# A change to a kernel

A Trainium2 kernel in raw Bass for eight cores. Each change is traced through the code before it is run; then its result is given, and at the end why.

## The inputs

From the reference program:

~~~python
D_MODEL = 1024
BATCH = 1
SEQ = 1024
DEPTH = 1
DEC_BATCH = 8
DEC_SEQ = 8
PAST_LEN = 8192
PAGE_SIZE = 128
D_MIX = D_MODEL
GLA_WIDTH = D_MIX // 2
RG_WIDTH = D_MIX - GLA_WIDTH
N_GLA_HEADS = 4
GLA_DV = GLA_WIDTH // N_GLA_HEADS
GLA_DK = GLA_DV // 2
GLA_QK = N_GLA_HEADS * GLA_DK
GATE_RANK = 16
GATE_TAU = 16.0
GLA_CHUNK = 64
RG_BLOCKS = 8
RG_BLOCK_W = RG_WIDTH // RG_BLOCKS
RG_C = 8.0
CONV_W = 4
D_FF = -(-8 * D_MODEL // (3 * 256)) * 256
DN_ALPHA = (2.0 * DEPTH) ** 0.25
DN_BETA = (8.0 * DEPTH) ** -0.25
LN_EPS = 1e-5
RMS_EPS = 1e-6
IN_SIZES = (GLA_QK, GLA_QK, GLA_WIDTH, GLA_WIDTH, GATE_RANK, RG_WIDTH, RG_WIDTH)
D_IN = sum(IN_SIZES)
IN_SPLITS = tuple(int(s) for s in np.cumsum(IN_SIZES)[:-1])
kernel_name = "hymba_gla_rglru_deepnorm_step"
~~~

The reference program's inputs, by name, type and shape, before any split over the cores:

~~~text
x_prompt: float32 [1, 1024, 1024]
x_sample: float32 [8, 8, 1024]
state_gla: float32 [1, 8, 4, 64, 128]
state_rglru: float32 [1, 8, 512]
state_conv: float32 [1, 8, 3, 512]
w_in: float32 [1, 1024, 2576]
gla_w_gate: float32 [1, 16, 256]
gla_b_gate: float32 [1, 256]
gla_norm_g: float32 [1, 128]
rg_conv_w: float32 [1, 4, 512]
rg_conv_b: float32 [1, 512]
rg_w_a: float32 [1, 8, 64, 64]
rg_b_a: float32 [1, 512]
rg_w_x: float32 [1, 8, 64, 64]
rg_b_x: float32 [1, 512]
rg_lambda: float32 [1, 512]
w_out: float32 [1, 1024, 1024]
ln1_g: float32 [1, 1024]
ln1_b: float32 [1, 1024]
ffn_w_gate: float32 [1, 1024, 2816]
ffn_w_up: float32 [1, 1024, 2816]
ffn_w_down: float32 [1, 2816, 1024]
ln2_g: float32 [1, 1024]
ln2_b: float32 [1, 1024]
~~~

## The kernel

This version passes the check below. Parts that the changes do not touch are left out, as marked.

~~~python
from contextlib import ExitStack
import numpy as np
import concourse.bass as bass
from concourse import mybir
F32 = mybir.dt.float32
F32R = mybir.dt.float32r
ACT = mybir.ActivationFunctionType
ALU = mybir.AluOpType
CORES = 8
P = 128
D = 1024
KC = D // P
SEQ = 1024
LS = 8
OWN = SEQ // CORES
PRE = SEQ - OWN
W = OWN + LS
T = PRE + W
NCH = 3
CN = T // NCH
F = 2816
NF = F // P
DK, DV, CHUNK, RANK = 64, 128, 64, 16
ZP = 2 * RANK
ZR = NCH * ZP
HIST = 3
XR_N = HIST + SEQ + HIST + LS
XR_W = XR_N + XR_N % 2 + 1
XW = XR_W - HIST
G_CUTS = [0, 346, 692, XW]
# ... lines 31 to 33 left out
NT = PRE // P
ALPHA = 2.0 ** 0.25
LN_EPS, RMS_EPS = 1e-5, 1e-6
GELU_A, GELU_S = 0.044715, 0.7978845608028654
C_Q, C_K, C_V, C_G, C_Z, C_XR, C_GR = 0, 256, 512, 1024, 1536, 1552, 2064
BLK = 16
N_OWN = 14
B_WO = N_OWN * KC
B_GU = B_WO + KC * KC
B_DN = B_GU + NF * 2 * KC
N_PIECES = (B_DN + KC * NF) // BLK
P_WO, P_GU, P_DN = B_WO // BLK, B_GU // BLK, B_DN // BLK
SLOTS = 8
KEY_TILES, XR_TILES = [3, 4], [0, 1, 2, 5]
N_WT = len(KEY_TILES + XR_TILES)
N_TILES = N_WT + NT
RING = 3
RING_TILES = [*range(N_WT + 2), N_TILES - 1]
COLUMN_TILES = [n for n in range(N_TILES) if n not in RING_TILES]
(PA_CW, PA_CB, PA_BA, PA_BX, PA_LAM, PA_BG, PA_GN, PA_L1G, PA_L1B, PA_L2G, PA_L2B, PA_H0, PA_HIST,
 PA_N) = np.cumsum([0, 16, 4, 4, 4, 4, 2, 1, KC, KC, KC, KC, 4, 12]).tolist()
RG_C, GLA_C = range(4, 8), range(0, 4)
WO = ([(d, c) for d in range(3) for c in RG_C] + [(d, c) for d in range(3) for c in GLA_C]
      + [(d, c) for d in range(3, KC) for c in (*RG_C, *GLA_C)])
WO_BANKS = (3, 6, 7)
LN_M = 4
LN_CEN = [(4, 5), (0, 2), (2, 4), (5, 6), (6, 7), (7, 8)]
assert LN_M == 4
LN_EARLY = 4
LN_ACT = 6
LN_ORDER = [c for part in LN_CEN for c in range(*part)]
SHIFT_BANK = 1
X_CUTS = [8, 4, 4]
N_WARM = 12
UNITS = [(t, k) for k in range(NCH) for t in (0, 1)] + [(t, k) for t in range(2, N_WT) for k in range(NCH)]
KD_BANKS = [6, 7, 4, 5, 6, 7, 6]
Z_AT, LOWRANK_AT, GATES_AT = 8, 9, [7, 11, 15]
Z_BANK = (Z_AT + 2) % 4
M_BANKS = [(len(UNITS) + i) % 4 for i in range(4)]
KEYS_READ = UNITS.index((KEY_TILES[-1], NCH - 1)) + 1
LOG_EXP, TANH_EXP, SQRT, SILU_TANH = (
    "natural_log_exp_and_others", "exp_and_others", "sqrt_and_others", "silu_and_others")
class Steps:
    def __init__(self, eng, sem):
        self.eng, self.sem, self.n = eng, sem, 0
    def __call__(self, ins):
        ins.then_inc(self.sem, 1)
        self.n += 1
        self.eng.wait_ge(self.sem, self.n)
def build(nc, xt, xn, xo, zw_in, wt, stream, par_in, gw_in, wgate_in, mask_in, state_in,
          y_out, st_out_d, sp_out, ss_out):
    with ExitStack() as ctx:
        BASE, END = 16512, 229344
        room = [BASE]
        def at(name, shape, offset, dt=F32):
            return nc.alloc_sbuf_tensor_at(name, shape, dt, offset=offset)
        def size(shape):
            return -(-4 * int(np.prod(shape[1:])) // 32) * 32
        def region(nbytes):
            o = room[0]
            room[0] += -(-nbytes // 32) * 32
            assert room[0] <= END, room[0] - END
            return o
        def new(name, shape, dt=F32):
            return at(name, shape, region(size(shape)), dt)
        class Pack:
            def __init__(self, offset, nbytes):
                self.o, self.end = offset, offset + nbytes
            def __call__(self, name, shape, dt=F32):
                out = at(name, shape, self.o, dt)
                self.o += size(shape)
                assert self.o <= self.end, (name, self.o - self.end)
                return out
        def sem(name):
            return ctx.enter_context(nc.semaphore(name))
        R_X = region(2 * KC * T * 4)
        CHUNK_AT = [R_X + 2 * (NCH - 1 - k) * KC * CN * 4 for k in range(NCH)]
        x_raw = [at(f"x_raw{k}", [P, KC, CN], CHUNK_AT[k]) for k in range(NCH)]
        xl = [at(f"xl{k}", [P, KC, CN], CHUNK_AT[k], F32R) for k in range(NCH)]
        xh = [at(f"xh{k}", [P, KC, CN], CHUNK_AT[k] + KC * CN * 4, F32R) for k in range(NCH)]
        slot = [at(f"slot{s}", [P, BLK, P], R_X + s * BLK * P * 4) for s in range(SLOTS)]
        assert SLOTS * BLK * P * 4 <= 2 * KC * T * 4
        COLUMN_SLOTS = [SLOTS - 2, SLOTS - 1, SLOTS - 4, SLOTS - 3]
        assert R_X + (SLOTS - 2) * BLK * P * 4 >= CHUNK_AT[0] and R_X + (SLOTS - 4) * BLK * P * 4 >= CHUNK_AT[1]
        x_own = new("x_own", [P, KC, W])
        R_RING = region(RING * 8192)
# ... lines 120 to 126 left out
        z_w = new("z_w", [P, KC, ZP])
        xr = new("xr", [P, 4, XR_W])
        R_RG = region(8 * size([P, XW]))
# ... lines 130 to 142 left out
        first, corr = late("first", [P, 2, W]), late("corr", [P, 2, 2])
        R_CUM = region(max(size([P, 2, T]), 2 * size([P, XW])))
        cum = at("cum", [P, 2, T], R_CUM)
        R_KEY = region(size([P, 2, T]))
        key = at("key", [P, 2, T], R_KEY)
        kdt_h = at("kdt_h", [P, NT, 2 * P], R_KEY, F32R)
        R_SOFT = region(size([P, 2, T]))
# ... lines 150 to 152 left out
        R_Z = region(2 * size([P, T]))
        z, m01 = at("z", [ZR, CN], R_Z), at("m01", [P, T], R_Z + size([P, T]))
        kdt_l = at("kdt_l", [P, NT, 2 * P], R_Z, F32R)
        R_HS = region(size([P, XW]))
        hs = at("hs", [P, XW], R_HS)
        xz = [t1[1], t2[1], tn[1], soft[:, 0, :], soft[:, 1, :], cum[:, 0, :], cum[:, 1, :], hs]
# ... lines 159 to 180 left out
        e0, e1, e2, e3 = (new(n, [P, 4]) for n in ("e0", "e1", "e2", "e3"))
        be = new("be", [P, 2])
        def pa(a, n):
            return par[:, a:a + n]
        cw = pa(PA_CW, 16).rearrange("p (j c) -> p j c", j=4)
        hba, hbx, kp, kn = (pk[:, j, :] for j in range(4))
        ps = [ctx.enter_context(nc.psum_tensor(f"ps{b}", [P, 512], F32)) for b in range(8)]
        z_loaded, par_loaded, gw_loaded, mask_loaded = (
            sem(n) for n in ("z_loaded", "par_loaded", "gw_loaded", "mask_loaded"))
        wgate_loaded, xo_loaded, state_loaded = sem("wgate_loaded"), sem("xo_loaded"), sem("state_loaded")
        head_loaded = [[sem(f"head_loaded{n}_{i}") for i in range(2)] for n in range(2)]
        head_high, head_low = ([sem(f"{name}{n}") for n in range(2)] for name in ("head_high", "head_low"))
        x_loaded = [sem(f"x_loaded{i}") for i in range(sum(X_CUTS))]
        tile_loaded = [sem(f"tile_loaded{b}") for b in range(len(tile_at))]
        piece_loaded = [sem(f"piece_loaded{s}") for s in range(SLOTS)]
        stored = sem("stored")
        ones_made, ident_made, consts_made = sem("ones_made"), sem("ident_made"), sem("consts_made")
        xz_loaded = [sem(f"xz_loaded{c}") for c in range(KC)]
        x_high, x_low, tile_high, tile_low = (sem(n) for n in ("x_high", "x_low", "tile_high", "tile_low"))
        z_done, z_read = sem("z_done"), sem("z_read")
        proj_done, proj_read, lowrank_done, lowrank_read = (
            sem(n) for n in ("proj_done", "proj_read", "lowrank_done", "lowrank_read"))
        abs_ready, exp_done, soft_ready, cum_ready, ex_ready, kd_ready, be_ready = (
            sem(n) for n in ("abs_ready", "exp_done", "soft_ready", "cum_ready", "ex_ready", "kd_ready", "be_ready"))
        lam_ready, pk_ready = sem("lam_ready"), sem("pk_ready")
# ... lines 206 to 227 left out
        def bc(x, n):
            return x.rearrange("p (o w) -> p o w", o=1).broadcast_to([P, n, W])
        HEADS = [slice(0, 2), slice(2, 5), slice(5, KC)]
        def pair_banks(j, u):
            return ((u + 1) % 4, (u + 2) % 4) if j == 0 else (2 + 2 * j, 3 + 2 * j)
        def gate_banks(c, j):
            return pair_banks(j, GATES_AT[c]) if c < 3 else ((4, 5), (6, 7), (4, 5))[j]
        def tile_slot(n):
            return RING_TILES.index(n) % RING if n in RING_TILES else RING + COLUMN_TILES.index(n)
        X_PARTS = [(k, slice(c, c + KC // X_CUTS[k])) for k in range(NCH) for c in range(0, KC, KC // X_CUTS[k])]
        X_FIRST = [(k, c.start) for k, c in X_PARTS]
        block = ctx.enter_context(nc.Block())
        @block.sync
        def _(sp):
            def x_part(i):
                k, c = X_PARTS[i]
                sp.dma_start(x_raw[k][:, c, :], xt[k][:, c, :]).then_inc(x_loaded[i], 16)
            def tile(n):
                if n in RING_TILES:
                    m = RING_TILES.index(n) - RING
                    if m >= 0:
                        sp.wait_ge(proj_done, UNITS.index((m, NCH - 1)) + 1)
                else:
                    sp.wait_ge(proj_done, UNITS.index((N_WT - 1, COLUMN_TILES.index(n) // 2)) + 1)
                src = wt[n] if n < N_WT else xn[n - N_WT].rearrange("p (c n) -> p c n", c=KC)
                b = tile_slot(n)
                sp.dma_start(raw[b][:, :, :], src).then_inc(tile_loaded[b], 16)
            def piece(n):
                if n in COLUMN_SLOTS:
                    sp.wait_ge(m_done, COLUMN_TILES[COLUMN_SLOTS.index(n)] - N_WT + 1)
                if n >= SLOTS:
                    m = n - SLOTS
                    if m < P_WO:
                        sp.wait_ge(own_done, 2 * m + 2)
                    elif m < P_GU:
                        sp.wait_ge(wo_done, WO[(m - P_WO) * BLK + BLK - 1][0] + 1)
                    elif m < P_DN:
                        sp.wait_ge(up_done, m - P_GU + 1)
                    else:
                        sp.wait_ge(down_used, m - P_DN + 1)
                sp.dma_start(slot[n % SLOTS][:, :, :], stream[n]).then_inc(piece_loaded[n % SLOTS], 16)
            def head(n, i):
                sp.dma_start(raw[n][:, HEADS[i], :], wt[n][:, HEADS[i], :]).then_inc(
                    head_loaded[n][i] if i < 2 else tile_loaded[n], 16)
            head(0, 0)
            x_part(0)
            x_part(1)
            head(1, 0)
            head(0, 1)
            x_part(2)
            x_part(3)
            head(1, 1)
            x_part(4)
            head(0, 2)
            x_part(5)
            head(1, 2)
            for i in range(6, X_CUTS[0]):
                x_part(i)
            sp.dma_start(par[:, :], par_in).then_inc(par_loaded, 16)
            for i in range(X_CUTS[0], len(X_PARTS)):
                x_part(i)
            tile(2)
            sp.dma_start(gw[:, :, :], gw_in).then_inc(gw_loaded, 16)
            sp.dma_start(z_w[:, :, :], zw_in).then_inc(z_loaded, 16)
            sp.dma_start(wgate[:, :, :], wgate_in).then_inc(wgate_loaded, 16)
            for c in range(KC):
                sp.dma_start(xz[c][:, 0:T].rearrange("p (k n) -> p k n", k=NCH), xt[:, :, c, :].rearrange("k p n -> p k n")
                             ).then_inc(xz_loaded[c], 16)
            tile(3)
            sp.dma_start(mask[:, :], mask_in.broadcast_to([P, XW])).then_inc(mask_loaded, 16)
            sp.dma_start(x_own[:, :, :], xo).then_inc(xo_loaded, 16)
            sp.dma_start(s_s[:, :, :], state_in).then_inc(state_loaded, 16)
            for n in range(RING + 1, N_TILES):
                tile(n)
            sp.wait_ge(proj_done, len(UNITS))
            for n in range(N_PIECES):
                piece(n)
# ... lines 305 to 316 left out
        def _(pool):
            step = Steps(pool, pool_step)
            pool.memset(ones_dv[:, :], 1.0 / DV).then_inc(ones_made, 1)
            step(pool.memset(m01[:, :], 1.0))
            pool.memset(m01[:, PRE:PRE + OWN:CHUNK], 0.0)
            pool.memset(m01[:, PRE + OWN:PRE + OWN + 1], 0.0)
            pool.memset(m01[:, 0:1], 0.0)
            pool.wait_ge(par_loaded, 16)
            pool.memset(xr[:, :, 0:HIST], 0.0)
            pool.memset(xr[:, :, XR_N:XR_W], 0.0)
            pool.tensor_copy(xr[:, :, HIST + SEQ:HIST + SEQ + HIST],
                             pa(PA_HIST, 12).rearrange("p (c w) -> p c w", c=4))
            pool.memset(eps[:, :], RMS_EPS)
            pool.memset(ln_eps[:, :], LN_EPS)
            pool.memset(ones_d[:, :], 1.0 / D).then_inc(consts_made, 1)
            step(pool.memset(ident[:, :], 1.0))
            pool.affine_select(out=ident[:, :], in_=ident[:, :], compare_op=ALU.is_equal, fill=0.0, base=0,
                               pattern=[[-1, P]], channel_multiplier=1).then_inc(ident_made, 1)
            step(pool.memset(causal[:, :], 1.0))
            pool.affine_select(out=causal[:, :], in_=causal[:, :], compare_op=ALU.is_ge, fill=0.0, base=0,
                               pattern=[[1, P]], channel_multiplier=-1).then_inc(ident_made, 1)
            pool.wait_ge(gates_done, 4 * NCH)
            pool.memset(sc[:, :, :], 0.0).then_inc(sc_cleared, 1)
            for i in range(2):
                n = len(LN_CEN) * i
                pool.wait_ge(r_ready, LN_M * i + 2)
                step(pool.tensor_tensor(part_sum[:, :], res[:, 0, :], res[:, 1, :], ALU.add))
                pool.wait_ge(r_ready, LN_M * i + 3)
                pool.tensor_tensor(part_sum[:, :], part_sum[:, :], res[:, 2, :], ALU.add).then_inc(mean_part, 1)
                pool.wait_ge(sqr_ready, n + 3)
                step(pool.tensor_tensor(sqr[:, 0:2, :], sqr[:, 0:2, :], sqr[:, 2:4, :], ALU.add))
                step(pool.tensor_tensor(sqr[:, 0, :], sqr[:, 0, :], sqr[:, 1, :], ALU.add))
                step(pool.tensor_tensor(sqr[:, 0, :], sqr[:, 0, :], sqr[:, 4, :], ALU.add))
                pool.wait_ge(sqr_ready, n + 4)
                pool.tensor_tensor(sqr[:, 0, :], sqr[:, 0, :], sqr[:, 5, :], ALU.add).then_inc(var_part, 1)
        @block.tensor
        def _(pe):
            pe.wait_ge(ones_made, 1)
            def keep_warm(n):
                for i in range(n):
                    pe.matmul(ps[7][:, 0:P], ones_dv[:, :], ones_dv[:, :], start=True, stop=True)
            keep_warm(N_WARM)
            def unit(u):
                t, k = UNITS[u]
                if u >= 4:
                    pe.wait_ge(proj_read, u - 3)
                if u - 1 == LOWRANK_AT:
                    pe.wait_ge(lowrank_read, 2)
                if u - 1 in GATES_AT:
                    pe.wait_ge(gates_read, NCH * GATES_AT.index(u - 1) + 1)
                if k == 0:
                    pe.wait_ge(tile_low, t + 1)
                for c in range(KC):
                    ins = products(u, c)
                ins.then_inc(proj_done, 1)
            def low_rank_in():
                pe.wait_ge(z_loaded, 16)
                pe.wait_ge(proj_read, Z_AT - 1)
                for c in range(KC):
                    pe.wait_ge(xz_loaded[c], 16)
                    for k in range(NCH):
                        r = slice(ZP * k, ZP * k + ZP)
                        ins = pe.matmul(ps[Z_BANK][r, 0:CN], z_w[:, c, :], xz[c][:, k * CN:(k + 1) * CN], start=(c == 0),
                                        stop=(c == KC - 1))
                ins.then_inc(z_done, 1)
            def products(u, c):
                t, k = UNITS[u]
                out, b = ps[u % 4][:, 0:CN], t % RING
                pe.matmul(out, hi[b][:, c, :], xh[k][:, c, :], start=(c == 0), stop=False)
                pe.matmul(out, hi[b][:, c, :], xl[k][:, c, :], start=False, stop=False)
                return pe.matmul(out, lo[b][:, c, :], xh[k][:, c, :], start=False, stop=(c == KC - 1))
            def start_units():
                def x_ready(c):
                    pe.wait_ge(x_low, c + 1)
                def head_ready(n, i):
                    if i < 2:
                        pe.wait_ge(head_low[n], i + 1)
                    else:
                        pe.wait_ge(tile_low, n + 1)
                head_ready(0, 0)
                for c in range(0, 2):
                    x_ready(c)
                    products(0, c)
                head_ready(1, 0)
                for c in range(0, 2):
                    products(1, c)
                head_ready(0, 1)
                for c in range(2, 4):
                    x_ready(c)
                    products(0, c)
                head_ready(1, 1)
                for c in range(2, 4):
                    products(1, c)
                x_ready(4)
                products(0, 4)
                products(1, 4)
                head_ready(0, 2)
                x_ready(5)
                products(0, 5)
                head_ready(1, 2)
                products(1, 5)
                for c in range(6, KC):
                    x_ready(c)
                    first, second = products(0, c), products(1, c)
                first.then_inc(proj_done, 1)
                second.then_inc(proj_done, 1)
            def chunk_unit(k):
                u = UNITS.index((0, k))
                if u >= 4:
                    pe.wait_ge(proj_read, u - 3)
                for c in range(KC):
                    if (k, c) in X_FIRST:
                        pe.wait_ge(x_low, X_FIRST.index((k, c)) + 1)
                    ins = products(u, c)
                ins.then_inc(proj_done, 1)
            def lowrank():
                pe.wait_ge(wgate_loaded, 16)
                pe.wait_ge(z_read, 1)
                pe.wait_ge(gates_read, NCH)
                pe.wait_ge(proj_read, LOWRANK_AT - 1)
                for p in range(2):
                    for k in range(NCH):
                        r = slice(ZP * k, ZP * k + RANK)
                        ins = pe.matmul(ps[pair_banks(k, LOWRANK_AT)[p]][:, 0:CN], wgate[r, p, :], z[r, :],
                                        start=True, stop=True)
                    ins.then_inc(lowrank_done, 1)
# ... lines 443 to 465 left out
            def turn_kd(t):
                if t == 0:
                    pe.wait_ge(ident_made, 1)
                    pe.wait_ge(kd_ready, 1)
                    pe.wait_ge(gates_read, 3 * NCH)
                if t >= 4:
                    pe.wait_ge(kdt_low, KD_BANKS.index(KD_BANKS[t]) + 1 if t < 6 else 5)
                for p in range(2):
                    ins = pe.transpose(ps[KD_BANKS[t]][:, p * P:(p + 1) * P], kd[:, p, t * P:(t + 1) * P], ident[:, :])
                ins.then_inc(kd_turned, 1)
            def state_products(t, pairs):
                b = tile_slot(N_WT + t)
                pe.wait_ge(kdt_low, t + 1)
                pe.wait_ge(tile_low, N_WT + t + 1)
                for i in pairs:
                    bank = M_BANKS[i]
                    if t == 0:
                        pe.wait_ge(proj_read, len(UNITS) - 3 + i)
                    for q in range(2):
                        d = 2 * i + q
# ... lines 486 to 491 left out
                if t < NT - 1:
                    ins.then_inc(m_done, 1)
            start_units()
            chunk_unit(1)
            unit(3)
            chunk_unit(2)
            for u in range(5, len(UNITS)):
                if u == Z_AT:
                    low_rank_in()
                if u == LOWRANK_AT:
# ... lines 502 to 521 left out
            def weight(b):
                n = b // BLK
                if b % BLK == 0:
                    pe.wait_ge(piece_loaded[n % SLOTS], 16 * (n // SLOTS + 1))
                return slot[n % SLOTS][:, b % BLK, :]
# ... lines 527 to 538 left out
            def own(n):
                if n == 0:
                    pe.wait_ge(xo_loaded, 16)
                if n >= 3:
                    pe.wait_ge(own_read, n - 2)
                for c in range(KC):
                    ins = pe.matmul(ps[n % 3][:, 0:W], weight(n * KC + c), x_own[:, c, :], start=(c == 0), stop=(c == KC - 1))
                ins.then_inc(own_done, 1)
# ... lines 547 to 611 left out
            def ln_sum(bank, src, start, stop):
                return pe.matmul(ps[bank][:, 0:W], ones_d[:, :], src, start=start, stop=stop)
            def wait_read(i, d):
                if d < LN_M:
                    pe.wait_ge(r_ready, LN_M * i + d + 1)
                else:
                    pe.wait_ge(cen_ready, len(LN_CEN) * i + LN_CEN.index((d, d + 1)) + 1)
            def ln_mean(i, bank):
                pe.wait_ge(mean_part, i + 1)
                ln_sum(bank, part_sum[:, :], True, False)
                pe.wait_ge(r_ready, LN_M * (i + 1))
                ln_sum(bank, res[:, LN_M - 1, :], False, True).then_inc(mean_done, 1)
            def ln_early(i, bank):
                pe.wait_ge(var_part, i + 1)
                ln_sum(bank, sqr[:, 0, :], True, False)
                pe.wait_ge(sqr_ready, len(LN_CEN) * (i + 1) - 1)
                ln_sum(bank, sqr[:, KC - 2, :], False, False)
                pe.wait_ge(shift_part, i + 1)
                ln_sum(SHIFT_BANK, shift_sum[:, :], True, False)
            def ln_last(i, bank):
                pe.wait_ge(cen_ready, len(LN_CEN) * (i + 1))
                ln_sum(SHIFT_BANK, cen[:, KC - 1, :], False, True).then_inc(shift_done, 1)
                pe.wait_ge(sqr_ready, len(LN_CEN) * (i + 1))
                ln_sum(bank, sqr[:, KC - 1, :], False, True).then_inc(var_done, 1)
# ... lines 636 to 650 left out
            def gate_up(f, m, c):
                return pe.matmul(ps[2 * m + f % 2][:, 0:W], weight(B_GU + (2 * f + m) * KC + c), x1[:, c, :],
                                 start=(c == 0), stop=(c == KC - 1))
            def first_gate_up(c):
                return [pe.matmul(ps[2 * m][:, 0:W + 2], weight(B_GU + m * KC + c), gained[:, c, :], start=(c == LN_ORDER[0]),
                                  stop=(c == LN_ORDER[-1])) for m in range(2)]
# ... lines 657 to 698 left out
        def _(act):
            step = Steps(act, act_step)
            def x_highs(i):
                k, c = X_PARTS[i]
                act.wait_ge(x_loaded[i], 16)
                act.activation(xh[k][:, c, :], x_raw[k][:, c, :], ACT.Copy).then_inc(x_high, 1)
            def tile_highs(n):
                b = tile_slot(n)
                act.wait_ge(tile_loaded[b], 16 * (RING_TILES.index(n) // RING + 1) if n in RING_TILES else 16)
                act.activation(hi[b][:, :, :], raw[b][:, :, :], ACT.Copy).then_inc(tile_high, 1)
            def read(u):
                t, k = UNITS[u]
                c0 = k * CN
                act.wait_ge(proj_done, u + 1)
                src = ps[u % 4]
                if t in KEY_TILES:
                    ins = act.activation(key[:, KEY_TILES.index(t), c0:c0 + CN], src[:, 0:CN], ACT.Copy)
                else:
                    n = min(CN, SEQ - c0)
                    ins = act.activation(xr[:, XR_TILES.index(t), HIST + c0:HIST + c0 + n], src[:, 0:n], ACT.Copy)
                    if n < CN:
                        ins = act.activation(xr[:, XR_TILES.index(t), HIST + SEQ + HIST:XR_N], src[:, n:CN], ACT.Copy)
                ins.then_inc(proj_read, 1)
            def head_highs(n, i):
                act.wait_ge(head_loaded[n][i] if i < 2 else tile_loaded[n], 16)
                act.activation(hi[n][:, HEADS[i], :], raw[n][:, HEADS[i], :], ACT.Copy).then_inc(
                    head_high[n] if i < 2 else tile_high, 1)
            act.preload_act_table_set(TANH_EXP)
            head_highs(0, 0)
            x_highs(0)
            x_highs(1)
            head_highs(1, 0)
            head_highs(0, 1)
            x_highs(2)
            x_highs(3)
            head_highs(1, 1)
            x_highs(4)
            head_highs(0, 2)
            x_highs(5)
            head_highs(1, 2)
            for i in range(6, sum(X_CUTS[:2])):
                x_highs(i)
            read(0)
            read(1)
            act.wait_ge(par_loaded, 16)
            step(act.activation(e0[:, :], pa(PA_LAM, 4), ACT.Abs))
            act.activation(e0[:, :], e0[:, :], ACT.Exp, scale=-1.0).then_inc(lam_ready, 1)
            for i in range(sum(X_CUTS[:2]), sum(X_CUTS)):
                x_highs(i)
            read(2)
            tile_highs(2)
            read(3)
            read(4)
            read(5)
            def rg_tanh(c, j):
                n = NCH * c + j
                b, cols, w = c % 2, slice(G_CUTS[j], G_CUTS[j + 1]), G_CUTS[j + 1] - G_CUTS[j]
                if j == 0:
                    act.wait_ge(pk_ready, 1)
                    if c >= 2:
                        act.wait_ge(rg_done, c - 1)
                act.wait_ge(gates_done, n + 1)
                for q in range(2):
                    own, other = slice(64 * q, 64 * q + 64), slice(64 - 64 * q, 128 - 64 * q)
                    src = ps[gate_banks(c, j)[q]]
                    act.activation(t1[b][own, cols], src[own, 0:w], ACT.Tanh, bias=hba[own, c:c + 1], scale=0.5)
                    ins = act.activation(t2[b][own, cols], src[other, 0:w], ACT.Tanh, bias=hbx[other, c:c + 1], scale=0.5)
                ins.then_inc(gates_read, 1)
            def kdt_highs(t):
                act.wait_ge(kd_turned, t + 1)
                act.activation(kdt_h[:, t, :], ps[KD_BANKS[t]][:, 0:2 * P], ACT.Copy).then_inc(kdt_high, 1)
            def rg_decays(c):
                b = c % 2
                act.wait_ge(gates_read, NCH * c + NCH)
                step(act.activation(tn[b][:, :], t1[b][:, :], ACT.Tanh, bias=kp[:, c:c + 1], scale=kp[:, c:c + 1]))
                act.activation(t1[b][:, :], t1[b][:, :], ACT.Exp, bias=kn[:, c:c + 1], scale=kn[:, c:c + 1]
                               ).then_inc(decay_ready, 1)
            def rg_root(c):
                b = c % 2
                act.wait_ge(room_ready, c + 1)
                act.activation(tn[b][:, :], tn[b][:, :], ACT.Sqrt, scale=-1.0).then_inc(root_ready, 1)
# ... lines 780 to 860 left out
            def own_reads(n):
                act.wait_ge(own_done, n + 1)
                src = ps[n % 3][:, 0:W]
                if n < 4:
                    ins = act.activation(v[:, n, :], src, ACT.Copy)
                elif n < 6:
                    ins = act.activation(qk[:, n - 4, :], src, ACT.Copy)
                elif n < 10:
                    ins = act.activation(gr[:, n - 6, :], src, ACT.Copy)
                else:
                    ins = act.activation(sg[:, n - 10, :], src, ACT.Silu)
                ins.then_inc(own_read, 1)
            def to_tokens(s):
                w = OWN if s == 0 else LS
                act.wait_ge(sc_done, s + 1)
                act.activation(k2t[s][0:w, :], ps[4][0:w, 0:2 * P], ACT.Copy)
                act.activation(vt[s][0:w, :], ps[5][0:w, :], ACT.Copy).then_inc(tok_ready, 1)
# ... lines 878 to 921 left out
            for f in range(NF):
                if f == 0:
                    act.wait_ge(first_ready, 1)
                    act.activation(sl[0][:, :], first[:, 0, :], ACT.Silu, bias=corr[:, 0, 1:2]).then_inc(silu_ready, 1)
                    continue
                act.wait_ge(gate_done, f + 1)
# ... lines 928 to 932 left out
        def _(dve):
            step = Steps(dve, dve_step)
            def x_lows(i):
                k, c = X_PARTS[i]
                dve.wait_ge(x_high, i + 1)
                dve.tensor_tensor(xl[k][:, c, :], x_raw[k][:, c, :], xh[k][:, c, :].bitcast(F32), ALU.subtract
                                  ).then_inc(x_low, 1)
            def head_lows(n, i):
                if i < 2:
                    dve.wait_ge(head_high[n], i + 1)
                else:
                    dve.wait_ge(tile_high, n + 1)
                dve.tensor_tensor(lo[n][:, HEADS[i], :], raw[n][:, HEADS[i], :], hi[n][:, HEADS[i], :].bitcast(F32),
                                  ALU.subtract).then_inc(head_low[n] if i < 2 else tile_low, 1)
            head_lows(0, 0)
            x_lows(0)
            x_lows(1)
            head_lows(1, 0)
            head_lows(0, 1)
            x_lows(2)
            x_lows(3)
            head_lows(1, 1)
            x_lows(4)
            head_lows(0, 2)
            x_lows(5)
            head_lows(1, 2)
            for i in range(6, sum(X_CUTS[:2])):
                x_lows(i)
            dve.wait_ge(lam_ready, 1)
            step(dve.tensor_scalar(e1[:, :], e0[:, :], 2.0, None, ALU.add))
            step(dve.reciprocal(e1[:, :], e1[:, :]))
            step(dve.tensor_tensor(e1[:, :], e0[:, :], e1[:, :], ALU.mult))
            step(dve.tensor_tensor(e2[:, :], e1[:, :], e1[:, :], ALU.mult))
            step(dve.tensor_scalar(e3[:, :], e2[:, :], 1 / 17, None, ALU.mult))
            for q in range(15, 1, -2):
                step(dve.scalar_tensor_tensor(out=e3[:, :], in0=e3[:, :], scalar=1.0 / q, in1=e2[:, :],
                                              op0=ALU.add, op1=ALU.mult))
            step(dve.scalar_tensor_tensor(out=e3[:, :], in0=e3[:, :], scalar=1.0, in1=e1[:, :],
                                          op0=ALU.add, op1=ALU.mult))
            step(dve.tensor_scalar(e2[:, :], pa(PA_LAM, 4), -1.0, 0.0, ALU.mult, ALU.max))
            step(dve.scalar_tensor_tensor(out=e3[:, :], in0=e3[:, :], scalar=2.0, in1=e2[:, :],
                                          op0=ALU.mult, op1=ALU.add))
            dve.tensor_scalar(kp, e3[:, :], 2.0, None, ALU.mult)
            dve.tensor_scalar(kn, e3[:, :], -4.0, None, ALU.mult)
            dve.tensor_scalar(hba, pa(PA_BA, 4), 0.5, None, ALU.mult)
            dve.tensor_scalar(hbx, pa(PA_BX, 4), 0.5, None, ALU.mult).then_inc(pk_ready, 1)
            for i in range(sum(X_CUTS[:2]), sum(X_CUTS)):
                x_lows(i)
            def tile_lows(n):
                b = tile_slot(n)
                dve.wait_ge(tile_high, n + 1)
                dve.tensor_tensor(lo[b][:, :, :], raw[b][:, :, :], hi[b][:, :, :].bitcast(F32), ALU.subtract
                                  ).then_inc(tile_low, 1)
            tile_lows(2)
            def rg_conv(c):
                if c >= 2:
                    dve.wait_ge(xc_used, c - 1)
                dve.wait_ge(proj_read, UNITS.index((XR_TILES[c], NCH - 1)) + 1)
                x = xc[c % 2]
                step(dve.tensor_scalar(x[:, :], xr[:, c, 0:XW], cw[:, 0, c:c + 1], par[:, PA_CB + c:PA_CB + c + 1],
                                       ALU.mult, ALU.add))
                for j in range(1, 4):
                    ins = dve.scalar_tensor_tensor(out=x[:, :], in0=xr[:, c, j:j + XW], scalar=cw[:, j, c:c + 1], in1=x[:, :],
                                                   op0=ALU.mult, op1=ALU.add)
                    if j < 3:
                        step(ins)
                ins.then_inc(conv_ready, 1)
            def rg_decay(c):
# ... lines 1001 to 1011 left out
                dve.scalar_tensor_tensor(out=t2[b][:, :], in0=t2[b][:, :], scalar=1.0, in1=xc[b][:, :],
                                         op0=ALU.add, op1=ALU.mult).then_inc(xc_used, 1)
            def rg_scan(c):
                b = c % 2
# ... lines 1016 to 1025 left out
                dve.tensor_copy(hs_own[:, c, OWN:W], hs[:, S0:S1])
                dve.tensor_copy(st_out[:, c, 2 * HIST:2 * HIST + 1], hs[:, SEQ - 1:SEQ])
                dve.tensor_copy(st_out[:, c, 2 * HIST + 1:2 * HIST + 2], hs[:, S1 - 1:S1]).then_inc(rg_done, 1)
            dve.wait_ge(consts_made, 1)
            rg_conv(0)
            rg_conv(1)
            tile_lows(3)
            rg_decay(0)
            tile_lows(4)
            dve.wait_ge(lowrank_read, 2 * NCH)
            dve.scalar_tensor_tensor(out=soft[:, :, :], in0=cum[:, :, :], scalar=-1.0, in1=cum[:, :, :],
                                     op0=ALU.mult, op1=ALU.max).then_inc(abs_ready, 1)
            rg_conv(2)
            dve.wait_ge(soft_ready, 1)
# ... lines 1040 to 1051 left out
            def kdt_lows(t):
                dve.wait_ge(kdt_high, t + 1)
                dve.tensor_tensor(kdt_l[:, t, :], ps[KD_BANKS[t]][:, 0:2 * P], kdt_h[:, t, :].bitcast(F32), ALU.subtract
                                  ).then_inc(kdt_low, 1)
# ... lines 1056 to 1126 left out
            def take(s):
                t0, w = (0, OWN) if s == 0 else (OWN, LS)
                dve.wait_ge(att_done, s + 1)
                dve.tensor_copy(o[:, :, t0:t0 + w], ps[6][:, :].rearrange("p (h c) -> p h c", h=4)[:, :, 0:w]
                                ).then_inc(o_ready, 1)
                state = s_p if s == 0 else s_s
                for p in range(2):
                    d = dec2[:, p:p + 1] if s == 0 else dec[1][:, p, 0:1]
                    ins = dve.scalar_tensor_tensor(out=state[:, p, :], in0=state[:, p, :], scalar=d,
                                                   in1=ps[7][:, p * DV:(p + 1) * DV], op0=ALU.mult, op1=ALU.add)
                ins.then_inc(state_ready, 1)
# ... lines 1138 to 1187 left out
                def shift_pair(k):
                    dve.tensor_tensor(cen[:, k:k + 2, :], cen[:, k:k + 2, :], bc(shift[:, :], 2), ALU.add).then_inc(shifted, 1)
                def scale_pair(k):
                    dve.wait_ge(shifted, (KC * i + k) // 2 + 1)
                    if k == 0:
                        dve.wait_ge(std_ready, i + 1)
                    dve.tensor_tensor(out[:, k:k + 2, :], cen[:, k:k + 2, :], bc(rstd[:, :], 2), ALU.mult
                                      ).then_inc(scaled_ready, 1)
# ... lines 1196 to 1233 left out
def _tiles(w, cols):
    return np.stack([w[:, c:c + P].reshape(-1, P, P).transpose(1, 0, 2) for c in cols])
def _lay_out(i):
# ... lines 1237 to 1240 left out
    def cols(x):
        return x.reshape(-1, P).T
# ... lines 1243 to 1269 left out
    for c in range(CORES):
        x = np.concatenate([stream_t[c * OWN:c * OWN + SEQ], a["x_sample"][c]])
        xT = x.T.reshape(KC, P, T).transpose(1, 0, 2)
# ... lines 1273 to 1278 left out
        mask = np.ones((1, XW), f32)
        mask[:, :PRE - c * OWN] = 0.0
        maps.append({
            "xt": np.ascontiguousarray(np.stack([xT[:, :, k * CN:(k + 1) * CN] for k in range(NCH)])),
            "xn": np.ascontiguousarray(x[:PRE].reshape(NT, P, D)),
            "xo": np.ascontiguousarray(xT[:, :, PRE:]),
            "zw_in": zw, "wt": wt, "stream": stream, "par_in": np.ascontiguousarray(par), "gw_in": gw,
# ... lines 1286 to 1290 left out
_OUTS = {"y_out": (P, KC, W), "st_out": (P, 4, 2 * HIST + 2), "sp_out": (P, 2, DV), "ss_out": (P, 2, DV)}
def kernel(**inputs):
# ... lines 1293 to 1296 left out
    args = [nc.dram_tensor(n, x.shape, mybir.dt.from_np(x.dtype), kind="ExternalInput").ap() for n, x in maps[0].items()]
    args += [nc.dram_tensor(n, s, F32, kind="ExternalOutput").ap() for n, s in _OUTS.items()]
# ... lines 1299 to 1302 left out
    def heads(s):
        return s.reshape(2, DK, 2, DV).transpose(2, 0, 1, 3).reshape(4, DK, DV)
# ... lines 1305 to 1316 left out
~~~

## The check

Each version is built for the chip and then run in the instruction-level simulator with its race detector on. The run must end, and the outputs must be finite and agree with the reference within bounds. A version can fail by a data race, a semaphore race, a deadlock, NaN or inf, wrong values, a read of memory that it has not written, or a refusal by the build. The simulator fills memory that was never written with NaN and refuses most reads of bytes that still belong to an earlier tile. The race detector takes semaphore waits and drains, with what follows from them, as order. Queue order serves between TensorE's matmuls and transposes, except in the row-tile case below; on another engine it does not order a compute instruction's write after an earlier compute instruction's read, whatever the distance. It also counts as data races, when nothing orders them, two engines on one PSUM bank and 32-partition quadrant, reads included; two matmuls from different row tiles of one tiling mode into one bank and quadrant; and two Pool instructions in which different Q7 cores both read or both write the same 16 partitions, the cores being counted from each operand's start partition. A wait on an engine's compute instruction covers its earlier compute instructions. Most reads of SBUF or PSUM bytes last written under another tensor's name are refused, padding included.

## Change 1, to the kernel above

~~~diff
--- before.py
+++ after.py
@@ -63,9 +63,10 @@
 LN_ACT = 6
 LN_ORDER = [c for part in LN_CEN for c in range(*part)]
 SHIFT_BANK = 1
-X_CUTS = [8, 4, 4]
 N_WARM = 12
-UNITS = [(t, k) for k in range(NCH) for t in (0, 1)] + [(t, k) for t in range(2, N_WT) for k in range(NCH)]
+UNITS = [(t, k) for t in range(N_WT) for k in range(NCH)]
+START = 2 * NCH
+START_ORDER = [(0, 1, 3, 4, 2, 5), range(START)]
 KD_BANKS = [6, 7, 4, 5, 6, 7, 6]
 Z_AT, LOWRANK_AT, GATES_AT = 8, 9, [7, 11, 15]
 Z_BANK = (Z_AT + 2) % 4
@@ -111,6 +112,8 @@
         x_raw = [at(f"x_raw{k}", [P, KC, CN], CHUNK_AT[k]) for k in range(NCH)]
         xl = [at(f"xl{k}", [P, KC, CN], CHUNK_AT[k], F32R) for k in range(NCH)]
         xh = [at(f"xh{k}", [P, KC, CN], CHUNK_AT[k] + KC * CN * 4, F32R) for k in range(NCH)]
+        x_all = at("x_all", [P, NCH, 2, KC, CN], R_X)
+        xr_all = at("xr_all", [P, NCH, 2, KC, CN], R_X, F32R)
         slot = [at(f"slot{s}", [P, BLK, P], R_X + s * BLK * P * 4) for s in range(SLOTS)]
         assert SLOTS * BLK * P * 4 <= 2 * KC * T * 4
         COLUMN_SLOTS = [SLOTS - 2, SLOTS - 1, SLOTS - 4, SLOTS - 3]
@@ -185,12 +188,14 @@
         cw = pa(PA_CW, 16).rearrange("p (j c) -> p j c", j=4)
         hba, hbx, kp, kn = (pk[:, j, :] for j in range(4))
         ps = [ctx.enter_context(nc.psum_tensor(f"ps{b}", [P, 512], F32)) for b in range(8)]
+        X_PARTS = [(c, slice(j, j + 1)) for c in range(2) for j in reversed(range(NCH))] + [
+            (c, slice(0, NCH)) for c in range(2, KC)]
         z_loaded, par_loaded, gw_loaded, mask_loaded = (
             sem(n) for n in ("z_loaded", "par_loaded", "gw_loaded", "mask_loaded"))
         wgate_loaded, xo_loaded, state_loaded = sem("wgate_loaded"), sem("xo_loaded"), sem("state_loaded")
         head_loaded = [[sem(f"head_loaded{n}_{i}") for i in range(2)] for n in range(2)]
         head_high, head_low = ([sem(f"{name}{n}") for n in range(2)] for name in ("head_high", "head_low"))
-        x_loaded = [sem(f"x_loaded{i}") for i in range(sum(X_CUTS))]
+        x_loaded = [sem(f"x_loaded{i}") for i in range(len(X_PARTS))]
         tile_loaded = [sem(f"tile_loaded{b}") for b in range(len(tile_at))]
         piece_loaded = [sem(f"piece_loaded{s}") for s in range(SLOTS)]
         stored = sem("stored")
@@ -228,20 +233,22 @@
         def bc(x, n):
             return x.rearrange("p (o w) -> p o w", o=1).broadcast_to([P, n, W])
         HEADS = [slice(0, 2), slice(2, 5), slice(5, KC)]
+        HEAD_FIRST = [part.start for part in HEADS]
         def pair_banks(j, u):
             return ((u + 1) % 4, (u + 2) % 4) if j == 0 else (2 + 2 * j, 3 + 2 * j)
         def gate_banks(c, j):
             return pair_banks(j, GATES_AT[c]) if c < 3 else ((4, 5), (6, 7), (4, 5))[j]
         def tile_slot(n):
             return RING_TILES.index(n) % RING if n in RING_TILES else RING + COLUMN_TILES.index(n)
-        X_PARTS = [(k, slice(c, c + KC // X_CUTS[k])) for k in range(NCH) for c in range(0, KC, KC // X_CUTS[k])]
-        X_FIRST = [(k, c.start) for k, c in X_PARTS]
+        X_LAST = [max(i for i, (d, _) in enumerate(X_PARTS) if d == c) for c in range(KC)]
+        def unit_bank(u):
+            return u % 4 if u >= 2 else 4 + u
         block = ctx.enter_context(nc.Block())
         @block.sync
         def _(sp):
             def x_part(i):
-                k, c = X_PARTS[i]
-                sp.dma_start(x_raw[k][:, c, :], xt[k][:, c, :]).then_inc(x_loaded[i], 16)
+                c, j = X_PARTS[i]
+                sp.dma_start(x_all[:, j, 0, c, :], xt[j, :, c, :].rearrange("k p n -> p k n")).then_inc(x_loaded[i], 16)
             def tile(n):
                 if n in RING_TILES:
                     m = RING_TILES.index(n) - RING
@@ -273,18 +280,16 @@
             x_part(0)
             x_part(1)
             head(1, 0)
+            for i in range(2, 6):
+                x_part(i)
             head(0, 1)
-            x_part(2)
-            x_part(3)
             head(1, 1)
-            x_part(4)
+            for i in range(6, 9):
+                x_part(i)
             head(0, 2)
-            x_part(5)
             head(1, 2)
-            for i in range(6, X_CUTS[0]):
-                x_part(i)
             sp.dma_start(par[:, :], par_in).then_inc(par_loaded, 16)
-            for i in range(X_CUTS[0], len(X_PARTS)):
+            for i in range(9, len(X_PARTS)):
                 x_part(i)
             tile(2)
             sp.dma_start(gw[:, :, :], gw_in).then_inc(gw_loaded, 16)
@@ -376,59 +381,35 @@
                     pe.wait_ge(xz_loaded[c], 16)
                     for k in range(NCH):
                         r = slice(ZP * k, ZP * k + ZP)
-                        ins = pe.matmul(ps[Z_BANK][r, 0:CN], z_w[:, c, :], xz[c][:, k * CN:(k + 1) * CN], start=(c == 0),
+                        ins = pe.matmul(ps[Z_BANK][r, 0:CN], z_w[:, c, :], xz[c][:, (NCH - 1 - k) * CN:(NCH - k) * CN], start=(c == 0),
                                         stop=(c == KC - 1))
                 ins.then_inc(z_done, 1)
             def products(u, c):
                 t, k = UNITS[u]
-                out, b = ps[u % 4][:, 0:CN], t % RING
+                out, b = ps[unit_bank(u)][:, 0:CN], t % RING
                 pe.matmul(out, hi[b][:, c, :], xh[k][:, c, :], start=(c == 0), stop=False)
                 pe.matmul(out, hi[b][:, c, :], xl[k][:, c, :], start=False, stop=False)
                 return pe.matmul(out, lo[b][:, c, :], xh[k][:, c, :], start=False, stop=(c == KC - 1))
             def start_units():
-                def x_ready(c):
-                    pe.wait_ge(x_low, c + 1)
-                def head_ready(n, i):
-                    if i < 2:
-                        pe.wait_ge(head_low[n], i + 1)
-                    else:
-                        pe.wait_ge(tile_low, n + 1)
-                head_ready(0, 0)
-                for c in range(0, 2):
-                    x_ready(c)
-                    products(0, c)
-                head_ready(1, 0)
-                for c in range(0, 2):
-                    products(1, c)
-                head_ready(0, 1)
-                for c in range(2, 4):
-                    x_ready(c)
-                    products(0, c)
-                head_ready(1, 1)
-                for c in range(2, 4):
-                    products(1, c)
-                x_ready(4)
-                products(0, 4)
-                products(1, 4)
-                head_ready(0, 2)
-                x_ready(5)
-                products(0, 5)
-                head_ready(1, 2)
-                products(1, 5)
-                for c in range(6, KC):
-                    x_ready(c)
-                    first, second = products(0, c), products(1, c)
-                first.then_inc(proj_done, 1)
-                second.then_inc(proj_done, 1)
-            def chunk_unit(k):
-                u = UNITS.index((0, k))
-                if u >= 4:
-                    pe.wait_ge(proj_read, u - 3)
                 for c in range(KC):
-                    if (k, c) in X_FIRST:
-                        pe.wait_ge(x_low, X_FIRST.index((k, c)) + 1)
-                    ins = products(u, c)
-                ins.then_inc(proj_done, 1)
+                    if c in HEAD_FIRST[:2]:
+                        pe.wait_ge(head_low[0], HEAD_FIRST.index(c) + 1)
+                    elif c == HEAD_FIRST[2]:
+                        pe.wait_ge(tile_low, 1)
+                    if c >= 2:
+                        pe.wait_ge(x_low, X_LAST[c] + 1)
+                    for u in START_ORDER[c == KC - 1]:
+                        t, k = UNITS[u]
+                        if c < 2 and t == 0:
+                            pe.wait_ge(x_low, X_PARTS.index((c, slice(NCH - 1 - k, NCH - k))) + 1)
+                        if u == NCH:
+                            if c in HEAD_FIRST[:2]:
+                                pe.wait_ge(head_low[1], HEAD_FIRST.index(c) + 1)
+                            elif c == HEAD_FIRST[2]:
+                                pe.wait_ge(tile_low, 2)
+                        ins = products(u, c)
+                        if c == KC - 1:
+                            ins.then_inc(proj_done, 1)
             def lowrank():
                 pe.wait_ge(wgate_loaded, 16)
                 pe.wait_ge(z_read, 1)
@@ -492,10 +473,7 @@
                 if t < NT - 1:
                     ins.then_inc(m_done, 1)
             start_units()
-            chunk_unit(1)
-            unit(3)
-            chunk_unit(2)
-            for u in range(5, len(UNITS)):
+            for u in range(START, len(UNITS)):
                 if u == Z_AT:
                     low_rank_in()
                 if u == LOWRANK_AT:
@@ -699,9 +677,9 @@
         def _(act):
             step = Steps(act, act_step)
             def x_highs(i):
-                k, c = X_PARTS[i]
+                c, j = X_PARTS[i]
                 act.wait_ge(x_loaded[i], 16)
-                act.activation(xh[k][:, c, :], x_raw[k][:, c, :], ACT.Copy).then_inc(x_high, 1)
+                act.activation(xr_all[:, j, 1, c, :], x_all[:, j, 0, c, :], ACT.Copy).then_inc(x_high, 1)
             def tile_highs(n):
                 b = tile_slot(n)
                 act.wait_ge(tile_loaded[b], 16 * (RING_TILES.index(n) // RING + 1) if n in RING_TILES else 16)
@@ -710,7 +688,7 @@
                 t, k = UNITS[u]
                 c0 = k * CN
                 act.wait_ge(proj_done, u + 1)
-                src = ps[u % 4]
+                src = ps[unit_bank(u)]
                 if t in KEY_TILES:
                     ins = act.activation(key[:, KEY_TILES.index(t), c0:c0 + CN], src[:, 0:CN], ACT.Copy)
                 else:
@@ -728,28 +706,22 @@
             x_highs(0)
             x_highs(1)
             head_highs(1, 0)
+            for i in range(2, 6):
+                x_highs(i)
             head_highs(0, 1)
-            x_highs(2)
-            x_highs(3)
             head_highs(1, 1)
-            x_highs(4)
+            for i in range(6, 9):
+                x_highs(i)
             head_highs(0, 2)
-            x_highs(5)
             head_highs(1, 2)
-            for i in range(6, sum(X_CUTS[:2])):
-                x_highs(i)
-            read(0)
-            read(1)
             act.wait_ge(par_loaded, 16)
             step(act.activation(e0[:, :], pa(PA_LAM, 4), ACT.Abs))
             act.activation(e0[:, :], e0[:, :], ACT.Exp, scale=-1.0).then_inc(lam_ready, 1)
-            for i in range(sum(X_CUTS[:2]), sum(X_CUTS)):
+            for i in range(9, len(X_PARTS)):
                 x_highs(i)
-            read(2)
             tile_highs(2)
-            read(3)
-            read(4)
-            read(5)
+            for u in range(START):
+                read(u)
             def rg_tanh(c, j):
                 n = NCH * c + j
                 b, cols, w = c % 2, slice(G_CUTS[j], G_CUTS[j + 1]), G_CUTS[j + 1] - G_CUTS[j]
@@ -933,9 +905,9 @@
         def _(dve):
             step = Steps(dve, dve_step)
             def x_lows(i):
-                k, c = X_PARTS[i]
+                c, j = X_PARTS[i]
                 dve.wait_ge(x_high, i + 1)
-                dve.tensor_tensor(xl[k][:, c, :], x_raw[k][:, c, :], xh[k][:, c, :].bitcast(F32), ALU.subtract
+                dve.tensor_tensor(xr_all[:, j, 0, c, :], x_all[:, j, 0, c, :], x_all[:, j, 1, c, :], ALU.subtract
                                   ).then_inc(x_low, 1)
             def head_lows(n, i):
                 if i < 2:
@@ -948,35 +920,15 @@
             x_lows(0)
             x_lows(1)
             head_lows(1, 0)
+            for i in range(2, 6):
+                x_lows(i)
             head_lows(0, 1)
-            x_lows(2)
-            x_lows(3)
             head_lows(1, 1)
-            x_lows(4)
+            for i in range(6, 9):
+                x_lows(i)
             head_lows(0, 2)
-            x_lows(5)
             head_lows(1, 2)
-            for i in range(6, sum(X_CUTS[:2])):
-                x_lows(i)
-            dve.wait_ge(lam_ready, 1)
-            step(dve.tensor_scalar(e1[:, :], e0[:, :], 2.0, None, ALU.add))
-            step(dve.reciprocal(e1[:, :], e1[:, :]))
-            step(dve.tensor_tensor(e1[:, :], e0[:, :], e1[:, :], ALU.mult))
-            step(dve.tensor_tensor(e2[:, :], e1[:, :], e1[:, :], ALU.mult))
-            step(dve.tensor_scalar(e3[:, :], e2[:, :], 1 / 17, None, ALU.mult))
-            for q in range(15, 1, -2):
-                step(dve.scalar_tensor_tensor(out=e3[:, :], in0=e3[:, :], scalar=1.0 / q, in1=e2[:, :],
-                                              op0=ALU.add, op1=ALU.mult))
-            step(dve.scalar_tensor_tensor(out=e3[:, :], in0=e3[:, :], scalar=1.0, in1=e1[:, :],
-                                          op0=ALU.add, op1=ALU.mult))
-            step(dve.tensor_scalar(e2[:, :], pa(PA_LAM, 4), -1.0, 0.0, ALU.mult, ALU.max))
-            step(dve.scalar_tensor_tensor(out=e3[:, :], in0=e3[:, :], scalar=2.0, in1=e2[:, :],
-                                          op0=ALU.mult, op1=ALU.add))
-            dve.tensor_scalar(kp, e3[:, :], 2.0, None, ALU.mult)
-            dve.tensor_scalar(kn, e3[:, :], -4.0, None, ALU.mult)
-            dve.tensor_scalar(hba, pa(PA_BA, 4), 0.5, None, ALU.mult)
-            dve.tensor_scalar(hbx, pa(PA_BX, 4), 0.5, None, ALU.mult).then_inc(pk_ready, 1)
-            for i in range(sum(X_CUTS[:2]), sum(X_CUTS)):
+            for i in range(9, len(X_PARTS)):
                 x_lows(i)
             def tile_lows(n):
                 b = tile_slot(n)
@@ -1026,6 +978,24 @@
                 dve.tensor_copy(hs_own[:, c, OWN:W], hs[:, S0:S1])
                 dve.tensor_copy(st_out[:, c, 2 * HIST:2 * HIST + 1], hs[:, SEQ - 1:SEQ])
                 dve.tensor_copy(st_out[:, c, 2 * HIST + 1:2 * HIST + 2], hs[:, S1 - 1:S1]).then_inc(rg_done, 1)
+            dve.wait_ge(lam_ready, 1)
+            step(dve.tensor_scalar(e1[:, :], e0[:, :], 2.0, None, ALU.add))
+            step(dve.reciprocal(e1[:, :], e1[:, :]))
+            step(dve.tensor_tensor(e1[:, :], e0[:, :], e1[:, :], ALU.mult))
+            step(dve.tensor_tensor(e2[:, :], e1[:, :], e1[:, :], ALU.mult))
+            step(dve.tensor_scalar(e3[:, :], e2[:, :], 1 / 17, None, ALU.mult))
+            for q in range(15, 1, -2):
+                step(dve.scalar_tensor_tensor(out=e3[:, :], in0=e3[:, :], scalar=1.0 / q, in1=e2[:, :],
+                                              op0=ALU.add, op1=ALU.mult))
+            step(dve.scalar_tensor_tensor(out=e3[:, :], in0=e3[:, :], scalar=1.0, in1=e1[:, :],
+                                          op0=ALU.add, op1=ALU.mult))
+            step(dve.tensor_scalar(e2[:, :], pa(PA_LAM, 4), -1.0, 0.0, ALU.mult, ALU.max))
+            step(dve.scalar_tensor_tensor(out=e3[:, :], in0=e3[:, :], scalar=2.0, in1=e2[:, :],
+                                          op0=ALU.mult, op1=ALU.add))
+            dve.tensor_scalar(kp, e3[:, :], 2.0, None, ALU.mult)
+            dve.tensor_scalar(kn, e3[:, :], -4.0, None, ALU.mult)
+            dve.tensor_scalar(hba, pa(PA_BA, 4), 0.5, None, ALU.mult)
+            dve.tensor_scalar(hbx, pa(PA_BX, 4), 0.5, None, ALU.mult).then_inc(pk_ready, 1)
             dve.wait_ge(consts_made, 1)
             rg_conv(0)
             rg_conv(1)
@@ -1279,7 +1249,7 @@
         mask = np.ones((1, XW), f32)
         mask[:, :PRE - c * OWN] = 0.0
         maps.append({
-            "xt": np.ascontiguousarray(np.stack([xT[:, :, k * CN:(k + 1) * CN] for k in range(NCH)])),
+            "xt": np.ascontiguousarray(np.stack([xT[:, :, k * CN:(k + 1) * CN] for k in reversed(range(NCH))])),
             "xn": np.ascontiguousarray(x[:PRE].reshape(NT, P, D)),
             "xo": np.ascontiguousarray(xT[:, :, PRE:]),
             "zw_in": zw, "wt": wt, "stream": stream, "par_in": np.ascontiguousarray(par), "gw_in": gw,
~~~

### Trace

1. The hunks, in order.
 - Constants: `X_CUTS` goes, `UNITS` becomes tile-major, `START = 6` and `START_ORDER` are new.
 - Allocations: `x_all` (F32) and `xr_all` (F32R), both `[P, 3, 2, 8, CN]` at `R_X`, over `x_raw`, `xl` and `xh`.
 - `X_PARTS` is now (channel block, slice of chunks); `x_loaded` has `len(X_PARTS)` semaphores.
 - `HEAD_FIRST`, `X_LAST` and `unit_bank` are new; `X_FIRST` goes.
 - SP: `x_part` loads into `x_all`, and the load order changes.
 - PE: `xz` column slices are reversed; `products` uses `unit_bank`; `start_units` now does six units; `chunk_unit` goes.
 - ACT: `x_highs` writes `xr_all` from `x_all`; `read` uses `unit_bank`; reads 0 to 5 come after `tile_highs(2)`.
 - DVE: `x_lows` reads two `x_all` slices and writes `xr_all`; the `pk` block moves after `tile_lows(2)` and the definitions.
 - Host: `xt` is stacked in reversed chunk order.

2. Geometry. OWN = 128, PRE = 896, W = 136, T = 1032, CN = 344. One half of a chunk is 8·344·4 = 11008 bytes and one chunk is 22016. `CHUNK_AT[k] = R_X + (2-k)*22016`, so k = 0 sits at index j = 2. In `x_all`, index (j, 0) starts at j·22016, the place of `x_raw[2-j]` and `xl[2-j]`; (j, 1) starts 11008 further, the place of `xh[2-j]`. Total is 3·22016 = 66048 = 2·8·1032·4, so the new tensors fit the region exactly.

3. Is the data in the right chunk? The host stacks k = 2, 1, 0, so `xt[j]` holds chunk 2-j. `x_part` copies `xt[j, :, c, :]`, rearranged to p, k, n, into `x_all[:, j, 0, c, :]`; both are `[P, len(j), 344]`. For `xz`, position j holds chunk 2-j, and PE reads `(NCH - 1 - k) * CN` onward: k = 0 reads columns 688 to 1031, which is chunk 0. Addresses and values agree.

4. Part order. `X_PARTS` has indices 0, 1, 2 for c = 0 with j = 2, 1, 0, indices 3, 4, 5 for c = 1, then 6 to 11 for c = 2 to 7 with all chunks: 12 parts. SP, ACT and DVE all go 0, 1, then 2 to 5, then 6 to 8, then 9 to 11. For c = 0, u = 0, PE looks up `slice(2, 3)` and waits `x_low` 1; u = 1 waits 2; u = 2 waits 3. At c = 2, `X_LAST[2]` = 6 gives a wait of 7; at c = 7, `X_LAST[7]` = 11 gives 12. Each wait is on an increment that comes from one in-order DVE stream, so the counts are meaningful.

5. Head waits. `HEAD_FIRST` is [0, 2, 5]. c = 0 waits `head_low[0]` 1, c = 2 waits 2, c = 5 waits `tile_low` 1. Tile 1 is first touched at u = 3 in both orders, where `head_low[1]` or `tile_low` 2 is waited. Units 4 and 5 follow in the queue. No head wait is missing.

6. PSUM banks. Units 0 to 5 use 4, 5, 2, 3, 0, 1: six separate banks, so six accumulation groups stay open without sharing a zero region. The Trainium skill's page on PSUM says `first_mm` clears its whole bank on the quadrants written; here nothing else is in any of them. `keep_warm` uses bank 7. Unit 6 uses bank 2 after `proj_read` 3, when unit 2 has been read; unit 7 uses bank 3 after 4; unit 8 uses bank 0 after 5, as unit 4 needs. `Z_BANK` is 2, and `low_rank_in` waits `proj_read` 7, covering the read of unit 6.

7. Can the new order stop? `proj_done` rises 1 to 6 at c = 7 in `range(START)` order, and ACT reads in that order. ACT gets there after parts 9 to 11 and `tile_highs(2)`, which wait only on loads. `tile(3)` waits `proj_done` 3 (tile 0, k = 2) and `tile(4)` waits 6; both are reachable. Tile 3 takes ring slot 0 only after tile 0's last product. `lam_ready` is raised by ACT before parts 9 to 11, and DVE raises `pk_ready` before `rg_conv(0)`, which needs `proj_read` 3; `rg_conv(1)` needs 6. ACT gives all six before it can reach `rg_tanh`. No cycle appears in these lines. The waits inside `gates` and the dispatch of the later units are left out.

8. Who writes the bytes, and under which name? DMA writes `x_all[:, j, 0, c, :]`. ACT waits `x_loaded[i]` and reads those bytes as `x_all`: same name, good. It then writes the high part with `act.activation(xr_all[:, j, 1, c, :], x_all[:, j, 0, c, :], ACT.Copy)`. The last name on that half is now `xr_all`.

9. DVE then runs `dve.tensor_tensor(xr_all[:, j, 0, c, :], x_all[:, j, 0, c, :], x_all[:, j, 1, c, :], ALU.subtract)`. Is the second input under the right name? For i = 0: j = 2, c = 0, bytes 2·22016 + 11008 = 55040 to 56415 of the region. They were written as `xr_all` and are read as `x_all`. The two come from separate `at(...)` calls, so they are two tensors, not a bitcast of one. The old line read `xh[k][:, c, :].bitcast(F32)`, which keeps the writer's tensor. The wait on `x_high` orders the accesses but does not change the owner. The check refuses most reads of bytes last written under another tensor's name. Nothing ever writes half 1 as `x_all`, so this holds on every schedule.

10. The PE reads have the same fault. `products` takes `xh[k][:, c, :]` and `xl[k][:, c, :]`, but no printed line of the new version writes either name; their bytes come from `xr_all`. So repairing the DVE operand alone would leave the matmuls refused.

11. Operand legality. The DVE inputs are both in SBUF from partition 0, so no quadrant mismatch arises. Output over the first input has the same elements in place, as intended. The matmul operands remain F32R on both sides, and their producers write an F32R tensor. No printed line gives the build a reason to refuse.

12. Forecast. Geometry, counts, banks and chunk order close. What remains is ownership. The first refused read should be DVE's `x_all[:, 2, 1, 0, :]` in `x_lows(0)`, certain on every schedule, with the reads of `xh` and `xl` by PE behind it. This points to a refused read of memory that holds another tensor's data, before any output can be compared.

Verdict before the run: it reads memory that it has not written, or goes out of bounds (chance of passing: 7 in 100).

### Result

The version read memory that it had not written, or went out of bounds.

~~~text
RuntimeError: Attempt to read data for sbuf tensor x_all_58 (id: 15) accessed memory that's potentially conflicting with
  - xr_all_59 (line 90, 
~~~

## Trying a fix

Step 9 found the refused DVE read: x_all_58 is the second input x_all[:, j, 1, c, :], and xr_all_59 is the name ACT wrote there. Step 10 names its siblings, the xh and xl operands. Both need access through xr_all. The message is cut after line 90.

~~~diff
--- before.py
+++ after.py
@@ -111,8 +111,7 @@
         CHUNK_AT = [R_X + 2 * (NCH - 1 - k) * KC * CN * 4 for k in range(NCH)]
         x_raw = [at(f"x_raw{k}", [P, KC, CN], CHUNK_AT[k]) for k in range(NCH)]
-        xl = [at(f"xl{k}", [P, KC, CN], CHUNK_AT[k], F32R) for k in range(NCH)]
-        xh = [at(f"xh{k}", [P, KC, CN], CHUNK_AT[k] + KC * CN * 4, F32R) for k in range(NCH)]
         x_all = at("x_all", [P, NCH, 2, KC, CN], R_X)
         xr_all = at("xr_all", [P, NCH, 2, KC, CN], R_X, F32R)
+        xl, xh = ([xr_all[:, NCH - 1 - k, h, :, :] for k in range(NCH)] for h in range(2))
         slot = [at(f"slot{s}", [P, BLK, P], R_X + s * BLK * P * 4) for s in range(SLOTS)]
         assert SLOTS * BLK * P * 4 <= 2 * KC * T * 4
@@ -908,5 +907,5 @@
                 c, j = X_PARTS[i]
                 dve.wait_ge(x_high, i + 1)
-                dve.tensor_tensor(xr_all[:, j, 0, c, :], x_all[:, j, 0, c, :], x_all[:, j, 1, c, :], ALU.subtract
+                dve.tensor_tensor(xr_all[:, j, 0, c, :], x_all[:, j, 0, c, :], xr_all[:, j, 1, c, :].bitcast(F32), ALU.subtract
                                   ).then_inc(x_low, 1)
             def head_lows(n, i):
~~~

The high parts are now read through their writer's tensor, and xl and xh become views of xr_all at the same addresses, so the matmuls read the owner too. Loads stay in x_all and are read before the subtraction overwrites them. The region does not grow and no count changes. The risks are an ownership check that treats a three-chunk strided read as one span, and a hidden ordering fault in the later units. Chance of passing: 76 in 100.

The patched version passed the check.

The pass confirms that reads through `xr_all` are accepted, also with the three-chunk strided parts whose ownership the forecast doubted. The message names a refused read of `x_all` over `xr_all`, and the DVE operand is the only read of `x_all` that the patch altered, so that fault is borne out. The `xh`/`xl` operands were mended in the same patch, and no run shows their refusal by itself. The addresses, waits and order are those of the failing version, so the patch only quiets the check and gives up nothing of the change. The patched version was not run on a chip. `x_raw` is now unused in the printed lines.

## Why change 1 failed

The rule comes from the stated check: most reads of bytes last written under another tensor's name are refused, and two `at(...)` calls at one offset make two tensors. Before the change, `xh[k][:, c, :].bitcast(F32)` in `x_lows` kept the writer's tensor, and `products` read the same `xh` and `xl` that ACT and DVE had written.

By the code, the addresses and bits are the same either way, and `dve.wait_ge(x_high, i + 1)` already orders the read after the write. So only the checker objects to these reads, and the repair makes the names agree without altering any byte (chip not run).

The trace in hindsight. The forecast was right, and by the true cause. Step 9 decided it, with the two `at(...)` allocations and the lost `.bitcast(F32)`. Its address, 2·22016 + 11008 = 55040, up to 56415, recounts correctly. The 12 parts, the banks 4, 5, 2, 3, 0, 1 and the waits of 3 and 6 on `proj_done` also recount.

Step 10's second fault was real in the code, but the run stopped before showing it. The patched version does not have it, since `xl` and `xh` are now taken from `xr_all`. Step 7 left the waits inside `gates` and the later dispatch open. The patched version keeps the new order of units, banks and `pk` block, and its run came to an end with no race reported, so no stop or race showed there either.

To carry over. When per-part tensors are replaced by a whole-region F32 and F32R pair at one offset, list for every read the name that last wrote those bytes, and where F32R-written bytes are read as F32, take them by `bitcast` of that name. Include readers that the diff leaves alone, such as `xh` and `xl` in `products`.
